# A change to a kernel

A Trainium2 kernel in Tile. Each change is traced through the code before it is run; then its result is given, and at the end why.

## The inputs

From the reference program:

~~~python
D_MODEL = 2048
BATCH = 1
SEQ = 256
DEPTH = 1
MLA_HEADS = 16
MLA_Q_RANK = 512
MLA_KV_RANK = 512
MLA_NOPE = 128
MLA_ROPE = 64
MLA_V = 128
MLA_QK_DIM = MLA_NOPE + MLA_ROPE
ROPE_THETA = 10000.0
FOX_HEADS = 16
FOX_HEAD_DIM = 128
FOX_FORGET_BIAS = 2.0
MLA_WIDTH = MLA_HEADS * MLA_V
FOX_WIDTH = FOX_HEADS * FOX_HEAD_DIM
MIX_WIDTH = MLA_WIDTH + FOX_WIDTH
Q_BLOCK = 128
PEER_HEADS = 8
PEER_QUERY_DIM = 256
PEER_HALF = PEER_QUERY_DIM // 2
PEER_N_KEYS = 128
PEER_N_EXPERTS = PEER_N_KEYS * PEER_N_KEYS
PEER_TOPK = 16
PEER_BLOCK = 128
NORM_EPS = 1e-6
IN_SPLIT_SIZES = (MLA_Q_RANK, MLA_KV_RANK, MLA_ROPE,
                  FOX_WIDTH, FOX_WIDTH, FOX_WIDTH, FOX_HEADS,
                  MLA_WIDTH, FOX_WIDTH)
IN_WIDTH = sum(IN_SPLIT_SIZES)
IN_SPLIT_POINTS = tuple(sum(IN_SPLIT_SIZES[:i + 1]) for i in range(len(IN_SPLIT_SIZES) - 1))
DEPTH_2 = 2
D_MIX = D_MODEL
A_HEADS = 4
A_HEAD_DIM = 128
A_QK_HALF = A_HEAD_DIM // 2
D_A = A_HEADS * A_HEAD_DIM
def setup_inputs(seed=0):
    out = dict(first_inputs(seed))
    for name, value in second_inputs(seed + 1).items():
        if name != "x":
            out[name + "_2"] = value
    return out
def setup_inputs(seed=0):
    import zlib
    import numpy as np
    out = dict(_drawn_inputs(seed))
    spreads = {}
    factors = {'mix_norm_g': 3.51,
     'b_gate': 6.904,
     'mla_q_latent_g': 7.251,
     'mla_kv_latent_g': 6.288,
     'mla_q_norm_g': 7.778,
     'mla_k_norm_g': 7.678,
     'fox_q_norm_g': 5.106,
     'fox_k_norm_g': 5.751,
     'diff_lambda_2': 6.771,
     'diff_head_gain_2': 30.409,
     'conv_b_2': 8.0,
     'conv_ln_g_2': 31.742,
     'conv_ln_b_2': 28.775}
    for name, (base, spread) in spreads.items():
        noise = np.random.default_rng([zlib.crc32(name.encode()), seed]).standard_normal(out[name].shape)
        drawn = base * np.exp(spread * noise) if base else spread * noise
        out[name] = __import__('jax').numpy.asarray(drawn.astype(out[name].dtype))
    for name, factor in factors.items():
        out[name] = (out[name] * factor).astype(out[name].dtype)
    return out
~~~

## The kernel

This version passes the check below. Parts that the changes do not touch are left out, as marked.

~~~python
import math
from contextlib import ExitStack
import numpy as np
import concourse.bass as bass
import concourse.tile as tile
from concourse import mybir
from concourse._compat import with_exitstack
F32 = mybir.dt.float32
F32R = mybir.dt.float32r
BF16 = mybir.dt.bfloat16
I32 = mybir.dt.int32
U32 = mybir.dt.uint32
AF = mybir.ActivationFunctionType
OP = mybir.AluOpType
AX = mybir.AxisListType
P, T, D, TB = 128, 256, 2048, 2
NEG = -1.0e30
PACE = 3.7
QT = 64
ALPHA = 4.0 ** 0.25
TWO_PI = 2.0 * math.pi
SHARED = {"rope": "k2", "pick": "k2", "ti": "k1"}
VEC = {}
# ... lines 24 to 28 left out
NVEC = _n
END = object()
class Task:
    def __init__(self, gen, after, at, apart, lane):
        self.gen, self.after, self.apart, self.lane = gen, [a for a in after if a is not None], apart, lane
        self.due = self.end = at + apart
        self.done = self.started = False
class Tasks:
    def __init__(self, apart, most):
        self.queue, self.apart, self.most, self.tick = [], apart, most, 0
        self.gap, self.free = [0, 0, 0, 0], [0, 0, 0, 0]
    def add(self, gen, after=(), apart=None, lane=0):
        t = Task(gen, list(after), self.tick, self.apart if apart is None else apart, lane)
        self.queue.append(t)
        return t
    def ready(self, t):
        return all(a.done and self.tick >= a.end for a in t.after) and self.tick >= t.due
    def step(self):
        self.tick += 1
        for lane in range(4):
            if self.tick < self.free[lane]:
                continue
            running = sum(t.started for t in self.queue if t.lane == lane)
            for t in self.queue:
                if t.lane != lane or (not t.started and running >= self.most) or not self.ready(t):
                    continue
                t.started = True
                self.free[lane] = max(self.free[lane], self.tick - 1) + self.gap[lane]
                wait = next(t.gen, END)
                if wait is END:
                    t.done, t.end = True, self.tick + t.apart
                    self.queue.remove(t)
                else:
                    t.due = max(t.due, self.tick - 1) + (t.apart if wait is None else wait)
                break
    def flush(self, tasks):
        for t in tasks:
            while not t.done:
                self.step()
class Job:
    def __init__(self, src, mm, pre=None, post=None, need=None, cols=2048, mid=None, by_token=False):
        self.src, self.mm, self.pre, self.post, self.need, self.cols, self.mid = src, mm, pre, post, need, cols, mid
        self.by_token = by_token
@with_exitstack
def hybrid_block_kernel(ctx: ExitStack, tc: tile.TileContext, a: dict, out: bass.AP):
    nc = tc.nc
    V, A, G, PE = nc.vector, nc.scalar, nc.gpsimd, nc.tensor
    const = ctx.enter_context(tc.tile_pool(name="const", bufs=1))
    res = ctx.enter_context(tc.tile_pool(name="res", bufs=1))
    wp = ctx.enter_context(tc.tile_pool(name="wp", bufs=4))
    s4p = ctx.enter_context(tc.tile_pool(name="s4p", bufs=16))
    s2p = ctx.enter_context(tc.tile_pool(name="s2p", bufs=7))
    smp = ctx.enter_context(tc.tile_pool(name="smp", bufs=24))
    accp = ctx.enter_context(tc.tile_pool(name="accp", bufs=4, space=bass.MemoryType.PSUM))
    sidep = ctx.enter_context(tc.tile_pool(name="sidep", bufs=4, space=bass.MemoryType.PSUM))
    dram = ctx.enter_context(tc.tile_pool(name="dram", bufs=1, space=bass.MemoryType.DRAM))
    ctx.enter_context(tc.manual_schedule())
    count = [0]
    def nm(s):
        count[0] += 1
        return f"{s}_{count[0]}"
    def s4(shape, dt=F32):
        return s4p.tile([P] + shape, dt, tag="s4", name=nm("s4"))
    def s2(shape, dt=F32):
        return s2p.tile([P] + shape, dt, tag="s2", name=nm("s2"))
    def small(n):
        t = smp.tile([P, 32], F32, tag="sm", name=nm("sm"))
        return t[:, 0:n]
    def kept(shape, dt=F32, name="kept", p=P):
        if name in SHARED:
            return const.tile([p] + shape, dt, name=nm(name), tag=SHARED[name], bufs=2)
        return const.tile([p] + shape, dt, name=nm(name))
    def acc():
        return accp.tile([P, 512], F32, tag="acc", name=nm("acc"))
    def side():
        return sidep.tile([P, 512], F32, tag="side", name=nm("side"))
    def row_bcast(src, off, n):
        return bass.AP(tensor=src.tensor, offset=src.offset + off, ap=[[0, P], [1, n]])
    X = res.tile([P, TB, D], F32, name="X")
# ... lines 108 to 112 left out
    def warm_up(n):
        ps = side()
        for _ in range(n):
            PE.matmul(ps, lhsT=warm[:, 0:P], rhs=warm, start=True, stop=True)
# ... lines 117 to 124 left out
    def vcol(name, i=0):
        return vec[:, VEC[name] + i:VEC[name] + i + 1]
    def copy_scaled(dst, src, scale):
        A.activation(out=dst, in_=src, func=AF.Copy, scale=scale)
    def rsqrt(src, n, scale, eps, post=1.0, between=()):
# ... lines 130 to 136 left out
        for _ in range(3):
# ... lines 138 to 145 left out
    def split(hi, lo, src):
        A.copy(out=hi, in_=src)
        V.tensor_tensor(out=lo, in0=src, in1=hi.bitcast(F32), op=OP.subtract)
    def split_scaled(hi, lo, src, scale):
        A.activation(out=hi, in_=src, func=AF.Copy, scale=scale)
        V.scalar_tensor_tensor(out=lo, in0=src, scalar=scale, in1=hi.bitcast(F32), op0=OP.mult, op1=OP.subtract)
    def split_rows(hi, lo, src, gain, k):
        for i in range(2):
            A.activation(out=hi[:, i, :], in_=src[:, i, :], func=AF.Copy, scale=vcol(gain, k + i))
        for i in range(2):
            V.scalar_tensor_tensor(out=lo[:, i, :], in0=src[:, i, :], scalar=vcol(gain, k + i),
                                   in1=hi[:, i, :].bitcast(F32), op0=OP.mult, op1=OP.subtract)
    def transposed(src_of, n):
        for c in range(0, n, 2):
            pt = side()
            pv = pt.rearrange("p (c t) -> p c t", c=2)
            for i in range(min(2, n - c)):
                for tb in range(TB):
                    PE.transpose(pv[:, i, tb * P:(tb + 1) * P], src_of(c + i, tb), ident)
            yield pv, c
    XT = {}
    def new_xt():
        XT["h"] = res.tile([P, 16, T], F32R, tag="xh", name=nm("xh"))
        XT["l"] = res.tile([P, 16, T], F32R, tag="xl", name=nm("xl"))
    def xt_chunk(kg, gain):
        xh, xl = XT["h"], XT["l"]
        for pv, c in transposed(lambda c, tb: X[:, tb, (kg * 4 + c) * P:(kg * 4 + c + 1) * P], 4):
            k = kg * 4 + c
            if gain is None:
                split(xh[:, k:k + 2, :], xl[:, k:k + 2, :], pv)
            else:
                split_rows(xh[:, k:k + 2, :], xl[:, k:k + 2, :], pv, gain, k)
    tasks = Tasks(4, 4)
    jobs = []
    def passes(ps, lh, ll, kc, wh, wl, start, stop, tbs, low=None):
        for tb in tbs:
            t = slice(tb * P, (tb + 1) * P)
            if low is not True:
                PE.matmul(ps[tb], lhsT=lh[:, kc, t], rhs=wh, start=start, stop=False)
                PE.matmul(ps[tb], lhsT=lh[:, kc, t], rhs=wl, start=False, stop=False)
            if low is not False:
                PE.matmul(ps[tb], lhsT=ll[:, kc, t], rhs=wh, start=False, stop=stop)
    def block_jobs(srcs, post, get=None, pre=None, need=None, mid=None, first_by_token=False, by_token=False,
                   own=None):
        st = {}
        n = len(srcs)
        for kg, src in enumerate(srcs):
            def mm(c, wh, wl, tbs, low=None, kg=kg):
                lh, ll = own(kg) if own else get() if get else (XT["h"], XT["l"])
                if kg == 0 and c == 0 and tbs[0] == 0 and not low:
                    st["ps"] = [acc(), acc()]
                kc = kg * 4 + c
                passes(st["ps"], lh, ll, c if own else kc, wh, wl, kc == 0, kc == 4 * n - 1, tbs, low)
            def at_end(*tb):
                post(st["ps"], *tb)
            jobs.append(Job(src, mm, pre=(lambda *tb, kg=kg: pre(kg, *tb)) if pre else None,
                            post=at_end if kg == n - 1 else None, need=need if kg == 0 else None,
                            mid=(lambda kg=kg: mid(kg)) if mid else None,
                            by_token=by_token or (first_by_token and kg == 0)))
    def add_jobs(srcs, get, need, first=None, after=None, last_by_token=False):
        for n, src in enumerate(srcs):
# ... lines 207 to 210 left out
                        V.tensor_tensor(out=X[:, tb, c], in0=X[:, tb, c], in1=ps[tb], op=OP.add)
                    else:
                        V.scalar_tensor_tensor(out=X[:, tb, c], in0=X[:, tb, c], scalar=first, in1=ps[tb],
                                               op0=OP.mult, op1=OP.add)
                if after:
                    after(n, *tbs)
            block_jobs([src], post, get=get, need=need, by_token=last_by_token and n == len(srcs) - 1)
    S = {}
    def start(kg):
        if kg == 0:
            new_xt()
            S["xss"] = small(8)
        xt_chunk(kg, "mix")
        if kg > 0:
            start_sums(kg)
    def start_sums(kg):
        junk = s2([512])
        for tb in range(TB):
            A.activation(out=junk, in_=X[:, tb, kg * 512:(kg + 1) * 512], func=AF.Square,
                         accum_out=S["xss"][:, 4 * tb + kg:4 * tb + kg + 1])
    def start_norm():
        rx = kept([TB], name="rx")
        tot = small(2)
        V.tensor_reduce(out=tot, in_=S["xss"].rearrange("p (b i) -> p b i", b=TB), axis=AX.X, op=OP.add)
        V.tensor_copy(out=rx, in_=rsqrt(tot, 2, 1.0 / D, 1e-6))
        S["rx"] = rx
    def rx(tb):
        return S["rx"][:, tb:tb + 1]
    def latent_post(name, gain):
        def post(ps):
            raw = s4([TB, 512])
            sq = s4([TB, 512])
            ss = small(2)
            for tb in range(TB):
                copy_scaled(raw[:, tb], ps[tb], rx(tb))
                A.activation(out=sq[:, tb], in_=ps[tb], func=AF.Square, scale=rx(tb), accum_out=ss[:, tb:tb + 1])
            r = kept([TB], name="rl")
            V.tensor_copy(out=r, in_=rsqrt(ss, 2, 1.0 / 512, 1e-6))
            S[name + "_r"] = r
            h, l = s4([4, T], F32R), s4([4, T], F32R)
            S[name] = (h, l)
            def work():
                for pv, c in transposed(lambda c, tb: raw[:, tb, c * P:(c + 1) * P], 4):
                    split_rows(h[:, c:c + 2, :], l[:, c:c + 2, :], pv, gain, c)
                yield END
            S[name + "_t"] = tasks.add(work())
        return post
    def rope_tables():
        posi = kept([TB], I32, "posi")
        G.dma_start(out=posi, in_=a["pos"])
        fr = s2([32])
        G.dma_start(out=fr, in_=row_bcast(a["freq"], 0, 32))
        gains = s2([2, 64])
        G.dma_start(out=gains.rearrange("p a b -> p (a b)"), in_=row_bcast(a["ropeg"], 0, 128))
        yield
        posf = small(TB)
        V.tensor_copy(out=posf, in_=posi)
        ang, k, r, c = (s2([TB, 32]) for _ in range(4))
        V.tensor_tensor(out=ang, in0=posf[:, :, None].to_broadcast([P, TB, 32]),
                        in1=fr[:, None, :].to_broadcast([P, TB, 32]), op=OP.mult)
        magic = 1.5 * 2.0 ** 23
        V.tensor_scalar(out=k, in0=ang, scalar1=1.0 / TWO_PI, scalar2=magic, op0=OP.mult, op1=OP.add)
        V.tensor_scalar(out=k, in0=k, scalar1=-magic, scalar2=None, op0=OP.add)
        c1 = 6.28125
        c2 = math.floor((TWO_PI - c1) * 2.0 ** 21) / 2.0 ** 21
        c3 = TWO_PI - c1 - c2
        V.scalar_tensor_tensor(out=r, in0=k, scalar=-c1, in1=ang, op0=OP.mult, op1=OP.add)
        V.scalar_tensor_tensor(out=r, in0=k, scalar=-c2, in1=r, op0=OP.mult, op1=OP.add)
        V.scalar_tensor_tensor(out=r, in0=k, scalar=-c3, in1=r, op0=OP.mult, op1=OP.add)
        V.tensor_scalar(out=r, in0=r, scalar1=3.1415925, scalar2=-3.1415925, op0=OP.min, op1=OP.max)
        A.activation(out=c, in_=r, func=AF.Sin, scale=0.5)
        A.activation(out=r, in_=r, func=AF.Sin)
        V.tensor_tensor(out=c, in0=c, in1=c, op=OP.mult)
        V.tensor_scalar(out=c, in0=c, scalar1=-2.0, scalar2=1.0, op0=OP.mult, op1=OP.add)
        tab = kept([2, 4, TB, 32], name="rope")
        for i in range(2):
            for j, (tr, h) in enumerate(((c, 0), (r, 1), (r, 0), (c, 1))):
                V.tensor_tensor(out=tab[:, i, j], in0=tr,
                                in1=gains[:, i, None, h * 32:(h + 1) * 32].to_broadcast([P, TB, 32]), op=OP.mult)
        S["rope"] = tab
        yield END
    def rotate(dst, src, which, nh):
        tab = S["rope"]
        t = s2([TB, nh, 32])
        x1, x2 = src[:, :, :, 0:32], src[:, :, :, 32:64]
        o1, o2 = dst[:, :, :, 0:32], dst[:, :, :, 32:64]
        def tb_(j):
            return tab[:, which, j][:, :, None, :].to_broadcast([P, TB, nh, 32])
        V.tensor_tensor(out=o1, in0=x1, in1=tb_(0), op=OP.mult)
        V.tensor_tensor(out=t, in0=x2, in1=tb_(1), op=OP.mult)
        V.tensor_tensor(out=o1, in0=o1, in1=t, op=OP.subtract)
        V.tensor_tensor(out=o2, in0=x1, in1=tb_(2), op=OP.mult)
        V.tensor_tensor(out=t, in0=x2, in1=tb_(3), op=OP.mult)
        V.tensor_tensor(out=o2, in0=o2, in1=t, op=OP.add)
    def small_job():
        st = {}
        def mm(part, wh, wl, tbs):
            if part == 0:
                st["ps"] = acc()[0:80, 0:T]
            ps = st["ps"]
            for c in range(4):
                kc = part * 4 + c
                h, l = wh[:, c * 80:(c + 1) * 80], wl[:, c * 80:(c + 1) * 80]
                PE.matmul(ps, lhsT=h, rhs=XT["h"][:, kc, :], start=kc == 0, stop=False)
                PE.matmul(ps, lhsT=h, rhs=XT["l"][:, kc, :], start=False, stop=False)
                PE.matmul(ps, lhsT=l, rhs=XT["h"][:, kc, :], start=False, stop=kc == 15)
        def post():
            kT = s2([T])
            A.copy(out=kT[0:80, :], in_=st["ps"])
            kp = kept([TB, 80], name="kp")
            def work():
                pt = side()
                for tb in range(TB):
                    PE.transpose(pt[:, tb * 80:(tb + 1) * 80], kT[0:80, tb * P:(tb + 1) * P], ident[0:80, 0:80])
                for tb in range(TB):
                    copy_scaled(kp[:, tb], pt[:, tb * 80:(tb + 1) * 80], rx(tb))
                yield END
            t = tasks.add(work())
            S["key_t"] = tasks.add(key_work(kp), [S["rope_t"], t])
            S["forget_t"] = tasks.add(forget_work(kp), [t])
        jobs.append(Job(a["wsm"], mm, post=post, cols=1280))
    def key_work(kp):
        ssk = kept([TB], name="ssk")
        sq = s2([TB, 64])
        V.tensor_tensor(out=sq, in0=kp[:, :, 0:64], in1=kp[:, :, 0:64], op=OP.mult)
        V.tensor_reduce(out=ssk, in_=sq, axis=AX.X, op=OP.add)
        kr = kept([TB, 1, 64], name="kr")
        rotate(kr, kp[:, :, None, 0:64], 1, 1)
        S["ssk"], S["kr"] = ssk, kr
        yield END
    def forget_work(kp):
        bf = s2([16])
        G.dma_start(out=bf, in_=row_bcast(a["bforget"], 0, 16))
        tri = s4([TB, T])
        G.dma_start(out=tri.rearrange("p b t -> p (b t)"), in_=a["cst"][:, 256:768])
        z, u, lf = s2([TB, 16]), s2([TB, 16]), s2([TB, 16])
        S["fd"] = dram.tile([16, T], F32, name="fd")
        yield
        V.tensor_tensor(out=z, in0=kp[:, :, 64:80], in1=bf[:, None, :].to_broadcast([P, TB, 16]), op=OP.add)
        A.activation(out=u, in_=z, func=AF.Abs)
        A.activation(out=u, in_=u, func=AF.Exp, scale=-1.0)
        A.activation(out=u, in_=u, func=AF.Ln, bias=1.0)
        V.scalar_tensor_tensor(out=lf, in0=z, scalar=0.0, in1=u, op0=OP.min, op1=OP.subtract)
        yield
        pf = side()[0:16, 0:T]
        for tb in range(TB):
            PE.matmul(pf, lhsT=lf[:, tb], rhs=tri[:, tb, :], start=tb == 0, stop=tb == TB - 1)
        F = s2([T])
        A.activation(out=F[0:16], in_=pf, func=AF.Copy, scale=-1.0)
        G.dma_start(out=S["fd"], in_=F[0:16])
        yield END
    def forget_bias(g):
        f, f0 = s4([4, T]), s2([4, P])
        G.dma_start(out=f.rearrange("p h t -> p (h t)"), in_=row_bcast(S["fd"], 4 * g * T, 4 * T))
        yield 8
        mask = causal[:, None, 0:P].to_broadcast([P, 4, P])
        V.tensor_tensor(out=f0, in0=f[:, :, 0:P], in1=mask, op=OP.add)
        V.tensor_tensor(out=f[:, :, P:T], in0=f[:, :, P:T], in1=mask, op=OP.add)
        S["fbias", g] = (f0, f)
        yield END
    def raw_of(ps, scales=None):
        raw = s4([TB, 512])
        for tb in range(TB):
            if scales is None:
                A.copy(out=raw[:, tb], in_=ps[tb])
            else:
                copy_scaled(raw[:, tb], ps[tb], scales(tb))
        return raw
    def head_sums(raw, nh, w):
        sq = s4([TB, nh, w])
        rv = raw.rearrange("p b (h d) -> p b h d", h=nh)
        A.activation(out=sq, in_=rv, func=AF.Square)
        ss = small(TB * nh)
        V.tensor_reduce(out=ss, in_=sq.rearrange("p b h d -> p (b h) d"), axis=AX.X, op=OP.add)
        return ss
    def scale_heads(raw, r, nh, w):
        rv = raw.rearrange("p b (h d) -> p b h d", h=nh)
        V.tensor_tensor(out=rv, in0=rv,
                        in1=r.rearrange("p (b h) -> p b h", b=TB)[:, :, :, None].to_broadcast([P, TB, nh, w]),
                        op=OP.mult)
    def exchange(src):
        gt = s4([TB, 4, 4, 32])
        mem = dram.tile([P, TB, 4, P], F32, name=nm("xm"))
        for tb in range(TB):
            V.transpose(out=gt[:, tb].rearrange("p q b c -> p b q c"), in_=src[:, tb])
        G.dma_start(out=mem, in_=gt.rearrange("p t q b c -> p t q (b c)"))
        back = src.rearrange("p t (i x) -> p t i x", i=4)
        for q in range(4):
            G.dma_start(out=back[32 * q:32 * q + 32], in_=mem[:, :, q].rearrange("(i r) t x -> r t i x", i=4))
        yield 12
        return back.rearrange("p t i (b c) -> p (t i) b c", b=4), gt.rearrange("p t q b c -> p (t q b c)")
    def by_32(dst):
        return dst.rearrange("p b (g c) -> p g b c", c=32)
    def to_heads(raw, *gains):
        back, free = yield from exchange(raw)
        dsts = [free.rearrange("p (h t) -> p h t", h=4)] + [s4([4, T]) for _ in gains[1:]]
        for dst, gain in zip(dsts, gains):
            copy_scaled(by_32(dst), back, gain)
        return dsts if len(dsts) > 1 else dsts[0]
    def fox_norm(key, raw, gain, post):
        def work():
            ss = head_sums(raw, 4, P)
            yield
            r = rsqrt(ss, 8, 1.0 / P, 1e-6, post)
            scale_heads(raw, r, 4, P)
            yield
            S[key] = yield from to_heads(raw, gain)
            yield END
        return work()
    def softmax_block(sc, b0, b1, sums):
        pr = s2([384])
        mx, nmax = small(2), small(2)
        parts = ((slice(0, 128), b0), (slice(128, 384), b1))
        for i, (c, bias) in enumerate(parts):
            V.tensor_tensor_reduce(out=pr[:, c], in0=sc[:, c], in1=bias, scale=1.0, scalar=-3.0e38, op0=OP.add,
                                   op1=OP.max, accum_out=mx[:, i:i + 1])
        V.tensor_scalar(out=nmax, in0=mx, scalar1=-1.0, scalar2=None, op0=OP.mult)
        for i, (c, bias) in enumerate(parts):
            A.activation(out=pr[:, c], in_=pr[:, c], func=AF.Exp, bias=nmax[:, i:i + 1],
                         accum_out=sums[:, i:i + 1])
        return pr
    def weights_transposed(pr):
        pt = side()
        for i in range(3):
            PE.transpose(pt[:, i * P:(i + 1) * P], pr[:, i * P:(i + 1) * P], ident)
        pts = s2([384])
        V.tensor_copy(out=pts, in_=pt[:, 0:384])
        return pts
    def values(pts, v, h):
        o = side()
        hs = slice(h * P, (h + 1) * P)
        PE.matmul(o[:, 0:128], lhsT=pts[:, 0:128], rhs=v[:, 0, hs], start=True, stop=True)
        PE.matmul(o[:, 128:256], lhsT=pts[:, 128:256], rhs=v[:, 0, hs], start=True, stop=False)
        PE.matmul(o[:, 128:256], lhsT=pts[:, 256:384], rhs=v[:, 1, hs], start=False, stop=True)
        return o
    def attention(parts, b0, b1, v, y, h):
        sc = side()
        qk(sc, parts)
        sums, rs = small(2), small(2)
        pr = softmax_block(sc, b0, b1, sums)
        V.reciprocal(out=rs, in_=sums)
        yield
        pts = weights_transposed(pr)
        yield
        o = values(pts, v, h)
        for tb in range(TB):
            V.tensor_scalar(out=y[:, tb, h * P:(h + 1) * P], in0=o[:, tb * P:(tb + 1) * P], scalar1=rs[:, tb:tb + 1],
                            scalar2=0.5, op0=OP.mult, op1=OP.mult)
        yield END
    def qk(sc, parts):
        for q0, k1, o0 in ((0, P, 0), (P, T, P)):
            for i, (q, k) in enumerate(parts):
                PE.matmul(sc[:, o0:o0 + k1], lhsT=q[:, q0:q0 + P], rhs=k[:, 0:k1], start=i == 0,
                          stop=i == len(parts) - 1)
    def fox_group(g):
        keys = {}
        def post_q(ps):
            raw = raw_of(ps, rx)
            keys["q"] = tasks.add(fox_norm(("fq", g), raw, vcol("fq"), 128 ** -0.5))
        def post_k(ps):
            raw = raw_of(ps, rx)
            keys["k"] = tasks.add(fox_norm(("fk", g), raw, vcol("fk"), 1.0))
            keys["f"] = tasks.add(forget_bias(g), [S["forget_t"]])
        def post_v(ps):
            v = raw_of(ps, rx)
            y = s4([TB, 512])
            S["yf", g] = y
            S["yf_t", g] = []
            def head(h):
                qT, kT = S["fq", g], S["fk", g]
                f0, f = S["fbias", g]
                yield from attention([(qT[:, h], kT[:, h])], f0[:, h], f[:, h], v, y, h)
            for h in range(4):
                S["yf_t", g].append(tasks.add(head(h), [keys["q"], keys["k"], keys["f"]]))
        w = a["win"]
        block_jobs([w[2 + g, k] for k in range(4)], post_q)
        block_jobs([w[6 + g, k] for k in range(4)], post_k)
        block_jobs([w[10 + g, k] for k in range(4)], post_v)
    def rope_q_jobs():
        ssr = kept([TB, 16], name="ssr")
        for b in range(2):
            def post(ps, b=b):
                r = S["cq_r"]
                raw = raw_of(ps, lambda tb: r[:, tb:tb + 1])
                def work():
                    sq = s4([TB, 8, 64])
                    rv = raw.rearrange("p b (h d) -> p b h d", h=8)
                    A.activation(out=sq, in_=rv, func=AF.Square)
                    V.tensor_reduce(out=ssr[:, :, 8 * b:8 * b + 8], in_=sq, axis=AX.X, op=OP.add)
                    yield
                    dst = s4([TB, 8, 64])
                    rotate(dst, rv, 0, 8)
                    S["qrot", b] = dst
                    S["ssr"] = ssr
                    yield END
                S["qrot_t", b] = tasks.add(work(), [S["rope_t"]])
            block_jobs([a["wqr"][b]], post, get=lambda: S["cq"], need=lambda: [S["cq_t"]])
    def mla_group(g):
        keys = {}
        def rope_T(src, apart):
            dst = s4([2, 2, T]) if apart else s2([2, T])
            sv = src.rearrange("p b h d -> p b (h d)")
            for pv, c in transposed(lambda c, tb: sv[:, tb, c * P:(c + 1) * P], 2):
                if not apart:
                    A.copy(out=dst, in_=pv)
                for i in range(2 if apart else 0):
                    copy_scaled(dst[:, :, i], pv, halves[:, i:i + 1])
            return dst
        def post_q(ps):
            r = S["cq_r"]
            raw = raw_of(ps, lambda tb: r[:, tb:tb + 1])
            def work():
                ss = head_sums(raw, 4, P)
                yield
                ssv = ss.rearrange("p (b h) -> p b h", b=TB)
                V.tensor_tensor(out=ssv, in0=ssv, in1=S["ssr"][:, :, 4 * g:4 * g + 4], op=OP.add)
                r = rsqrt(ss, 8, 1.0 / 192, 1e-6, 192 ** -0.5)
                scale_heads(raw, r, 4, P)
                qr = s2([TB, 4, 64])
                V.tensor_tensor(out=qr, in0=S["qrot", g // 2][:, :, 4 * (g % 2):4 * (g % 2) + 4, :],
                                in1=r.rearrange("p (b h) -> p b h", b=TB)[:, :, :, None].to_broadcast([P, TB, 4, 64]),
                                op=OP.mult)
                yield 9
                qr = rope_T(qr, False)
                S["mq", g] = ((yield from to_heads(raw, vcol("mq"))), qr)
                yield END
            keys["q"] = tasks.add(work(), [S["qrot_t", g // 2]])
        def post_k(ps):
            r = S["ckv_r"]
            raw = raw_of(ps, lambda tb: r[:, tb:tb + 1])
            def work():
                ss = head_sums(raw, 4, P)
                yield
                ssv = ss.rearrange("p (b h) -> p b h", b=TB)
                V.tensor_tensor(out=ssv, in0=ssv, in1=S["ssk"][:, :, None].to_broadcast([P, TB, 4]), op=OP.add)
                r = rsqrt(ss, 8, 1.0 / 192, 1e-6)
                scale_heads(raw, r, 4, P)
                kr = s2([TB, 4, 64])
                V.tensor_tensor(out=kr, in0=S["kr"].to_broadcast([P, TB, 4, 64]),
                                in1=r.rearrange("p (b h) -> p b h", b=TB)[:, :, :, None].to_broadcast([P, TB, 4, 64]),
                                op=OP.mult)
                yield 9
                kr = rope_T(kr, True)
                S["mk", g] = ((yield from to_heads(raw, vcol("mk"))), kr)
                yield END
            keys["k"] = tasks.add(work(), [S["key_t"]])
        def post_v(ps):
            r = S["ckv_r"]
            v = raw_of(ps, lambda tb: r[:, tb:tb + 1])
            y = s4([TB, 512])
            S["ym", g] = y
            S["ym_t", g] = []
            def head(h):
                (qT, qr), (kT, kr) = S["mq", g], S["mk", g]
                parts = [(qT[:, h], kT[:, h]), (qr[:, h // 2], kr[:, h // 2, h % 2])]
                yield from attention(parts, causal[:, 0:128], causal[:, 128:384], v, y, h)
            for h in range(4):
                S["ym_t", g].append(tasks.add(head(h), [keys["q"], keys["k"]]))
        block_jobs([a["wqn"][g]], post_q, get=lambda: S["cq"], need=lambda: [S["cq_t"]])
        block_jobs([a["wkn"][g]], post_k, get=lambda: S["ckv"], need=lambda: [S["ckv_t"]])
        block_jobs([a["wv"][g]], post_v, get=lambda: S["ckv"])
    def merged_task(key, m, scale=None):
        def work():
            back, _ = yield from exchange(m)
            h, l = s4([4, T], F32R), s4([4, T], F32R)
            S[key] = (h, l)
            if scale is None:
                split(by_32(h), by_32(l), back)
            else:
                for b in range(4):
                    split_scaled(by_32(h)[:, :, b], by_32(l)[:, :, b], back[:, :, b], scale)
            yield END
        S[key + ("t",)] = tasks.add(work(), apart=7, lane=1)
    def gate_jobs(kind, g):
        b = 14 + g + (4 if kind == "f" else 0)
        st = {}
        def pre(kg):
            if kg == 0:
                st["b"] = s2([512])
                G.dma_start(out=st["b"], in_=row_bcast(a["bgate"], (b - 14) * 512, 512))
        def post(ps):
            z = s4([TB, 512])
            for tb in range(TB):
                V.scalar_tensor_tensor(out=z[:, tb], in0=ps[tb], scalar=rx(tb), in1=st["b"], op0=OP.mult, op1=OP.add)
            A.activation(out=z, in_=z, func=AF.Tanh, scale=0.5)
            tasks.flush(S["y" + kind + "_t", g])
            y = S["y" + kind, g]
            V.scalar_tensor_tensor(out=z, in0=z, scalar=1.0, in1=y, op0=OP.add, op1=OP.mult)
            merged_task(("m" + kind, g), z)
        block_jobs([a["win"][b, k] for k in range(4)], post, pre=pre)
    def out_jobs(kind, g, after=None):
        key = ("m" + kind, g)
        kg = g + (4 if kind == "f" else 0)
        add_jobs([a["wout"][kg, n] for n in range(4)], lambda: S[key], lambda: [S[key + ("t",)]], after=after)
    def start_next(kg):
        if kg == 0:
            start_sums(0)
        if kg < 3:
            start(kg + 1)
        else:
            start_norm()
            S["rope_t"] = tasks.add(rope_tables())
    block_jobs([a["win"][0, k] for k in range(4)], latent_post("cq", "cq"), mid=start_next)
    block_jobs([a["win"][1, k] for k in range(4)], latent_post("ckv", "ckv"))
    small_job()
    fox_group(0)
    rope_q_jobs()
    mla_group(0)
    fox_group(1)
    mla_group(1)
    gate_jobs("m", 0)
    gate_jobs("f", 0)
    fox_group(2)
    out_jobs("m", 0)
    out_jobs("f", 0)
    mla_group(2)
    gate_jobs("m", 1)
    gate_jobs("f", 1)
    out_jobs("m", 1)
    fox_group(3)
    out_jobs("f", 1)
    jobs[-4].pre = lambda: S.update(clear_t=tasks.add(clear_tables(), apart=8, lane=1))
    mla_group(3)
    gate_jobs("m", 2)
    gate_jobs("f", 2)
    out_jobs("m", 2)
    out_jobs("f", 2)
    gate_jobs("m", 3)
    gate_jobs("f", 3)
    def ffn_chunk(n):
        if n == 0:
            new_xt()
            S["fss"] = kept([TB, 4], name="fss")
            S["chunk_t"] = {}
        sq = s2([512])
        for tb in range(TB):
            A.activation(out=sq, in_=X[:, tb, n * 512:(n + 1) * 512], func=AF.Square,
                         accum_out=S["fss"][:, tb, n:n + 1])
        def work():
            xt_chunk(n, "ffn")
            if n == 3:
                rf = kept([TB], name="rf")
                tot = small(TB)
                V.tensor_reduce(out=tot, in_=S["fss"], axis=AX.X, op=OP.add)
                V.tensor_copy(out=rf, in_=rsqrt(tot, 2, 1.0 / D, 1e-6))
                S["rf"] = rf
            yield END
        S["chunk_t"][n] = tasks.add(work(), apart=3, lane=1)
    def need_chunk(kg):
        tasks.flush([S["chunk_t"][kg]])
    def rf(tb):
        return S["rf"][:, tb:tb + 1]
    out_jobs("m", 3)
    out_jobs("f", 3, after=ffn_chunk)
    def keys_load():
        kk = [s4([8, 128]) for _ in range(2)]
        for i in range(2):
            G.dma_start(out=kk[i].rearrange("p a b -> p (a b)"), in_=a["keys"][:, i * 1024:(i + 1) * 1024])
        S["keys"] = kk
    def top8x2(vals, idx, src):
        rest = s2([src.shape[1]])
        V.max(out=vals[:, 0:8], in_=src)
        V.max_index(out=idx[:, 0:8], in_max=vals[:, 0:8], in_values=src)
        V.match_replace(out=rest, in_to_replace=vals[:, 0:8], in_values=src, imm_value=-3.0e38)
        V.max(out=vals[:, 8:16], in_=rest)
        V.max_index(out=idx[:, 8:16], in_max=vals[:, 8:16], in_values=rest)
    def peer_q_jobs():
        S["tv"] = [kept([8, 16], name="tv") for _ in range(TB)]
        S["tp"] = [kept([8, 16], U32, "tp") for _ in range(TB)]
        S["ti"] = [kept([2, 8, 16], name="ti") for _ in range(TB)]
        S["pick"] = [kept([2, 2, 8, 8], name="pick") for _ in range(TB)]
        S["gates_t"] = []
        for b in range(4):
            def post(ps, b=b):
                raw = raw_of(ps, rf)
                sc = s4([TB, 4, 128])
                def work():
                    qT = s4([4, T])
                    for pv, c in transposed(lambda c, tb: raw[:, tb, c * P:(c + 1) * P], 4):
                        A.copy(out=qT[:, c:c + 2, :], in_=pv)
                    yield
                    kk = S["keys"][b // 2]
                    for tb in range(TB):
                        pt = side()
                        for c in range(4):
                            PE.matmul(pt[:, c * P:(c + 1) * P], lhsT=qT[:, c, tb * P:(tb + 1) * P],
                                      rhs=kk[:, 4 * (b % 2) + c, :], start=True, stop=True)
                        A.copy(out=sc[:, tb], in_=pt.rearrange("p (c n) -> p c n", c=4))
                    yield END
                t = tasks.add(work(), apart=3)
                def top(tb, hh):
                    h = 2 * b + hh
                    v1 = small(32).rearrange("p (a b) -> p a b", a=2)
                    iu = small(32).bitcast(U32).rearrange("p (a b) -> p a b", a=2)
                    for half in range(2):
                        top8x2(v1[:, half], iu[:, half], sc[:, tb, 2 * hh + half])
                        if half == 0:
                            yield
                    V.tensor_copy(out=S["ti"][tb][:, :, h, :], in_=iu)
                    yield
                    cand = s2([16, 16])
                    V.tensor_tensor(out=cand, in0=v1[:, 0][:, :, None].to_broadcast([P, 16, 16]),
                                    in1=v1[:, 1][:, None, :].to_broadcast([P, 16, 16]), op=OP.add)
                    top8x2(S["tv"][tb][:, h], S["tp"][tb][:, h], cand.rearrange("p a b -> p (a b)"))
                    yield END
                rs = []
                for tb in range(TB):
                    ts = [tasks.add(top(tb, hh), [t], 1, 2) for hh in range(2)]
                    rs.append(tasks.add(route(tb, b), ts, 1, 2))
                S["gates_t"].append(tasks.add(scatter(b), rs + [S["clear_t"]], 1, 3))
            block_jobs([a["wpq"][b, k] for k in range(4)], post, pre=peer_pace if b == 0 else None)
    def route(tb, b):
        hs = slice(2 * b, 2 * b + 2)
        tv, tp, ti = S["tv"][tb][:, hs], S["tp"][tb][:, hs], S["ti"][tb][:, :, hs]
        pick = S["pick"][tb]
        gp = s2([2, 2, 16])
        gate, place = gp[:, 0], gp[:, 1]
        ab = s2([2, 2, 16], U32)
        V.tensor_tensor(out=gate, in0=tv, in1=tv[:, :, 0:1].to_broadcast([P, 2, 16]), op=OP.subtract)
        V.tensor_scalar(out=ab[:, 0], in0=tp, scalar1=4, scalar2=None, op0=OP.logical_shift_right)
        V.tensor_scalar(out=ab[:, 1], in0=tp, scalar1=15, scalar2=None, op0=OP.bitwise_and)
        A.activation(out=gate, in_=gate, func=AF.Exp)
        abf, ie = s2([2, 2, 16]), s2([2, 2, 16])
        V.tensor_copy(out=abf, in_=ab)
        yield
        sm, rs = small(2), small(2)
        V.tensor_reduce(out=sm, in_=gate, axis=AX.X, op=OP.add)
        V.reciprocal(out=rs, in_=sm)
        V.tensor_tensor(out=gate, in0=gate, in1=rs[:, :, None].to_broadcast([P, 2, 16]), op=OP.mult)
        for i in range(2):
            eq = s2([2, 16, 16])
            V.tensor_tensor(out=eq, in0=abf[:, i][:, :, :, None].to_broadcast([P, 2, 16, 16]),
                            in1=S["iota"][:, None, None, 0:16].to_broadcast([P, 2, 16, 16]), op=OP.is_equal)
            V.tensor_tensor(out=eq, in0=eq, in1=ti[:, i][:, :, None, :].to_broadcast([P, 2, 16, 16]), op=OP.mult)
            V.tensor_reduce(out=ie[:, i], in_=eq, axis=AX.X, op=OP.add)
            yield
        V.scalar_tensor_tensor(out=abf[:, 0], in0=ie[:, 0], scalar=32.0,
                               in1=S["lane"][:, None, :].to_broadcast([P, 2, 16]), op0=OP.mult, op1=OP.add)
        V.scalar_tensor_tensor(out=place, in0=ie[:, 1], scalar=float(P * QT), in1=abf[:, 0], op0=OP.mult, op1=OP.add)
        for to in range(2):
            for half in range(2):
                dst = pick[half * QT:(half + 1) * QT, to, :, hs]
                rows, ks = slice(to * QT, (to + 1) * QT), slice(8 * half, 8 * half + 8)
                V.tensor_copy(out=dst[:, 0], in_=gate[rows, :, ks])
                V.tensor_copy(out=dst[:, 1].bitcast(U32), in_=place[rows, :, ks])
        yield END
    def scatter(b):
        for h in (2 * b, 2 * b + 1):
            for k in range(8):
                for q, gd in enumerate(S["gd"]):
                    pick = S["pick"][q // 2][:, q % 2]
                    G.indirect_dma_start(
                        out=gd.rearrange("p i (n o) -> (p i n) o", o=1),
# ... lines 764 to 767 left out
    def clear_tables():
        S["gd"] = [dram.tile([P, 2, P * 32], F32, name=f"gd{q}") for q in range(T // QT)]
        for i in range(4):
            for gd in S["gd"]:
                nc.sync.dma_start(out=gd[:, i // 2, i % 2 * 2048:(i % 2 + 1) * 2048].rearrange("p (a b) -> p a b", a=8),
                                  in_=warm.bitcast(F32)[:, None, :].to_broadcast([P, 8, 256]))
                yield
        yield END
    def expert_in_jobs(g):
        def post(ps):
            ga = s4([TB, 512])
            for tb in range(TB):
                A.activation(out=ga[:, tb], in_=ps[tb], func=AF.Gelu, scale=rf(tb))
            gt = s4([TB, 4, 4, 32])
            S["ad", g] = dram.tile([P, TB, 4, P], F32, name=f"ad{g}")
            def work():
                for tb in range(TB):
                    V.transpose(out=gt[:, tb].rearrange("p q b c -> p b q c"), in_=ga[:, tb])
                    yield
                G.dma_start(out=S["ad", g], in_=gt.rearrange("p t q b c -> p t q (b c)"))
                yield END
            tasks.add(work(), (), 1)
        block_jobs([a["ut"][g, k] for k in range(4)], post)
    def weights_load(g):
        tasks.flush(S["gates_t"])
        aT, gg = s4([TB, 4, 4 * 32]), s4([T // QT, 2, 4 * 32])
        for q in range(4):
            G.dma_start(out=aT[32 * q:32 * q + 32],
                        in_=S["ad", g][:, :, q].rearrange("(i r) t x -> r t i x", i=4))
        for q, gd in enumerate(S["gd"]):
            G.dma_start(out=gg[:, q], in_=gd[:, :, g * 4 * 32:(g + 1) * 4 * 32])
        S["loaded", g] = (aT, gg)
    def weigh(g):
        def work():
            aT, gg = S["loaded", g]
            h, l = s4([4, T], F32R), s4([4, T], F32R)
            av = aT.rearrange("p t i x -> p (t i x)")
            V.tensor_tensor(out=av, in0=av, in1=gg.rearrange("p q i x -> p (q i x)"), op=OP.mult)
            hv, lv = (x.rearrange("p b (g c) -> p g b c", c=32) for x in (h, l))
            split(hv, lv, aT.rearrange("p t i (b c) -> p (t i) b c", b=4))
            S["W", g] = (h, l)
            yield END
        S["W_t", g] = tasks.add(work(), (), 1, 1)
    def expert_out_jobs(pair, after=None):
        gs = (2 * pair, 2 * pair + 1)
        n0 = len(jobs)
        for n in range(4):
            def post(ps, n=n):
                c = slice(n * 512, (n + 1) * 512)
                for tb in range(TB):
                    V.tensor_tensor(out=X[:, tb, c], in0=X[:, tb, c], in1=ps[tb], op=OP.add)
                if after:
                    after(n)
            block_jobs([a["pv"][g, n] for g in gs], post, own=lambda kg: S["W", gs[kg]],
                       need=lambda: [S["W_t", g] for g in gs])
        def prepare(at, pair):
            for i, g in enumerate((2 * pair, 2 * pair + 1)):
                jobs[at + i].pre = lambda g=g: weights_load(g)
                jobs[at + 3 + 2 * i].pre = lambda g=g: weigh(g)
# ... lines 827 to 830 left out
    def peer_pace(kg):
        if kg == 0:
            peer_start()
            tasks.gap[2], tasks.gap[3] = PACE, 6
        need_chunk(kg)
    peer_q_jobs()
    first_peer = len(jobs)
    def peer_start():
        iota, lane = kept([16], name="iota"), kept([16], name="lane")
        for dst, step, mul in ((iota, 1, 0), (lane, 0, 1)):
            G.iota(dst, pattern=[[step, 16]], base=0, channel_multiplier=mul,
                   allow_small_or_imprecise_dtypes=True)
        for i in range(1, 4):
            rows = slice(32 * i, 32 * i + 32)
            V.tensor_scalar(out=lane[rows], in0=lane[rows], scalar1=float(P * 32 * (i % 2) - 32 * i), scalar2=None,
                            op0=OP.add)
        S["iota"], S["lane"] = iota, lane
    for g in range(32):
        expert_in_jobs(g)
    jobs[first_peer - 12].pre = keys_load
    def x_chunk(n):
        if n == 0:
            new_xt()
            S["chunk_t"] = {}
        def work():
            xt_chunk(n, None)
            yield END
        S["chunk_t"][n] = tasks.add(work(), apart=3, lane=1)
    for pair in range(16):
        expert_out_jobs(pair, after=x_chunk if pair == 15 else None)
    def bias_tables():
# ... lines 862 to 869 left out
        scr = dram.tile([12, P * 384], F32, name="skew")
# ... lines 871 to 913 left out
    def lam_init(layer):
        return 0.8 - 0.6 * math.exp(-0.3 * layer)
    def head_bias(h):
        bt = S["bias"][h // 4][:, h % 4]
        return bt[:, 128:256], bt
    def layer(ly):
        w = a["w2"]
        L = {}
        def heads_post(name, *gains):
            def post(ps):
                raw = raw_of(ps)
                def work():
                    L[name] = yield from to_heads(raw, *gains)
                    yield END
                L[name + "_t"] = tasks.add(work(), apart=11)
            return post
        def silu_gate(ps, y, key, scale, tag):
            th = s4([TB, 512])
            for tb in range(TB):
                A.activation(out=th[:, tb], in_=ps[tb], func=AF.Tanh, scale=0.5)
                V.scalar_tensor_tensor(out=th[:, tb], in0=th[:, tb], scalar=1.0, in1=ps[tb], op0=OP.add, op1=OP.mult)
            tasks.flush(L[tag + "_t"])
            V.tensor_tensor(out=th, in0=th, in1=y(), op=OP.mult)
            merged_task((key, ly), th, scale)
        def diff_post(ps):
            v = raw_of(ps)
# ... lines 940 to 967 left out
            def norm():
                ss = head_sums(y, 4, P)
                yield
                r = rsqrt(ss, 8, 1.0 / P, 1e-5)
                scale_heads(y, r, 4, P)
                yield END
# ... lines 974 to 998 left out
        def conv_u(ps):
            L["cu"] = raw_of(ps)
        def conv_glu(ps):
# ... lines 1002 to 1007 left out
            for pad in pads:
                V.memset(pad[:, :, 0:30], 0.0)
            def work():
                for pv, c in transposed(lambda c, tb: u[:, tb, c * P:(c + 1) * P], 4):
                    A.activation(out=pads[c // 2][:, :, 30:286], in_=pv, func=AF.Copy, scale=0.5)
                yield
                cv = s4([4, T])
                for c in range(4):
                    pad = pads[c // 2][:, c % 2]
                    def tapw(k):
                        return vcol("dw", (ly * 4 + c) * 31 + k)
                    V.tensor_scalar(out=cv[:, c], in0=pad[:, 0:T], scalar1=tapw(0),
                                    scalar2=vcol("cb", ly * 4 + c), op0=OP.mult, op1=OP.add)
                    for k in range(1, 31):
                        V.scalar_tensor_tensor(out=cv[:, c], in0=pad[:, k:k + T], scalar=tapw(k), in1=cv[:, c],
                                               op0=OP.mult, op1=OP.add)
                        if k % 2 == 0:
                            yield 2.5
                yield
                hn = s4([TB, 512])
                st = small(24)
                sv = st.rearrange("p (b s) -> p b s", b=TB)
                for tb in range(TB):
                    pt = side()
                    for c in range(4):
                        PE.transpose(pt[:, c * P:(c + 1) * P], cv[:, c, tb * P:(tb + 1) * P], ident)
                    V.bn_stats(out=sv[:, tb, 0:6], in_=pt)
                    V.bn_aggr(out=sv[:, tb, 6:8], in_=sv[:, tb, 0:6])
                    A.copy(out=hn[:, tb], in_=pt)
                yield
                r = rsqrt(sv[:, :, 7], 2, 1.0, 1e-5)
                for tb in range(TB):
                    V.tensor_scalar(out=hn[:, tb], in0=hn[:, tb], scalar1=sv[:, tb, 6:7], scalar2=r[:, tb:tb + 1],
                                    op0=OP.subtract, op1=OP.mult)
                yield
                h, l = s4([4, T], F32R), s4([4, T], F32R)
                for pv, c in transposed(lambda c, tb: hn[:, tb, c * P:(c + 1) * P], 4):
                    z, th = s2([2, T]), s2([2, T])
                    for i in range(2):
                        j = ly * 4 + c + i
                        V.tensor_scalar(out=z[:, i], in0=pv[:, i], scalar1=vcol("cg", j), scalar2=vcol("cbeta", j),
                                        op0=OP.mult, op1=OP.add)
                    A.activation(out=th, in_=z, func=AF.Tanh, scale=0.5)
                    V.scalar_tensor_tensor(out=th, in0=th, scalar=1.0, in1=z, op0=OP.add, op1=OP.mult)
                    A.activation(out=h[:, c:c + 2], in_=th, func=AF.Copy, scale=0.5)
                    V.scalar_tensor_tensor(out=l[:, c:c + 2], in0=th, scalar=0.5, in1=h[:, c:c + 2].bitcast(F32),
                                           op0=OP.mult, op1=OP.subtract)
                L["cT"] = (h, l)
                yield END
            L["conv_t"] = tasks.add(work(), lane=2)
        def pw_post(ps):
            L["yc"] = raw_of(ps, lambda tb: 0.5)
            L["c_t"] = []
# ... lines 1061 to 1069 left out
        def blk(i, post, pre=None, first_by_token=False):
            block_jobs([w[ly, i, k] for k in range(4)], post, pre=pre, first_by_token=first_by_token)
# ... lines 1072 to 1085 left out
        blk(14, lambda ps: silu_gate(ps, lambda: L["yc"], "oc", None, "c"))
        def outs(kg, key, first=None, after=None):
            add_jobs([a["wo2"][ly, kg, n] for n in range(4)], lambda: S[key, ly], lambda: [S[key, ly, "t"]],
                     first=first, after=after, last_by_token=after is not None)
        outs(0, "oa", first=ALPHA)
# ... lines 1091 to 1109 left out
    def cols(n):
        return slice(n * 512, (n + 1) * 512)
    def centred(n, tb):
        xc = X[:, tb, cols(n)]
        V.scalar_tensor_tensor(out=xc, in0=xc, scalar=S["ln"][:, tb, 0:1], in1=S["gb", n][:, 0], op0=OP.subtract,
                               op1=OP.mult)
    def scaled(n, tb):
        xc = X[:, tb, cols(n)]
        V.scalar_tensor_tensor(out=xc, in0=xc, scalar=S["lnr", tb], in1=S["gb", n][:, 1], op0=OP.mult, op1=OP.add)
    def scaled_beside(n, tb):
        xc = X[:, tb, cols(n)]
        A.activation(out=xc, in_=xc, func=AF.Copy, scale=S["lnr", tb])
        G.tensor_tensor(out=xc, in0=xc, in1=S["gb", n][:, 1], op=OP.add)
# ... lines 1123 to 1134 left out
    def xt_block(tb):
        pt = side()
        pv = pt.rearrange("p (c t) -> p c t", c=4)
        for c in range(4):
            PE.transpose(pv[:, c, :], X[:, tb, c * P:(c + 1) * P], ident)
        h, l = (XT[k][:, 0:4, tb * P:(tb + 1) * P] for k in "hl")
        A.copy(out=h, in_=pv)
        return lambda: V.tensor_tensor(out=l, in0=pv, in1=h.bitcast(F32), op=OP.subtract)
    def norm_first(tb):
        S["rstd"] = rstd(tb)
        next(S["rstd"])
        if tb == 0:
            next(S["rstd"])
            centred(0, 0)
            next(S["rstd"])
            scaled(0, 0)
    def norm_chunk(n):
        for tb in range(TB):
            centred(n, tb)
        for tb in range(TB):
            scaled(n, tb)
# ... lines 1156 to 1173 left out
    def store(n, tb):
        nc.sync.dma_start(out=out[tb * P:(tb + 1) * P, cols(n)], in_=X[:, tb, cols(n)])
# ... lines 1176 to 1201 left out
    AHEAD, PIECES = 4, 7
    raws, parts = {}, {}
    def load(i, cuts=1):
        if i < len(jobs):
            n = jobs[i].cols // cuts
            raws[i] = wp.tile([P, 2048], F32, tag="raw", name=nm("raw"), bufs=AHEAD)
            for c in range(0, jobs[i].cols, n):
                nc.sync.dma_start(out=raws[i][:, c:c + n], in_=jobs[i].src[:, c:c + n])
    def convert(piece):
        i, q = divmod(piece, 4)
        if i < len(jobs):
            c = jobs[i].cols // 4
            h = wp.tile([P, 512], F32R, tag="hi", name=nm("hi"), bufs=PIECES + 1)
            l = wp.tile([P, 512], F32R, tag="lo", name=nm("lo"), bufs=PIECES + 1)
# ... lines 1216 to 1220 left out
    def load_x(n):
        c = slice(n * 512, (n + 1) * 512)
        nc.sync.dma_start(out=X[:, :, c], in_=a["x"][:, c].rearrange("(b p) d -> p b d", p=P))
# ... lines 1224 to 1234 left out
    def convert_to(n):
        while made[0] < n:
            convert(made[0])
            made[0] += 1
# ... lines 1239 to 1271 left out
def _tiles(w):
    k, n = w.shape
    return np.ascontiguousarray(
        w.reshape(k // 512, 4, P, n // 512, 512).transpose(3, 0, 2, 1, 4)).reshape(n // 512, k // 512, P, 2048)
def _rows(w):
    return np.ascontiguousarray(_tiles(w).swapaxes(0, 1))
def _columns(v):
    v = np.asarray(v)
    return np.ascontiguousarray(v.reshape(-1, P).T)
# ... lines 1281 to 1345 left out
def kernel(**inputs):
    import concourse.bacc as bacc
    from concourse.bass_utils import run_bass_kernel_spmd
    arr = _layout(inputs)
    nc = bacc.Bacc("TRN2", target_bir_lowering=False, num_devices=1)
    aps = {k: nc.dram_tensor(f"in_{k}_dram", v.shape, mybir.dt.from_np(v.dtype), kind="ExternalInput").ap()
           for k, v in arr.items()}
    out = nc.dram_tensor("out_0_dram", (T, D), F32, kind="ExternalOutput").ap()
# ... lines 1354 to 1358 left out
~~~

## The check

Each version is built for the chip and then run in the instruction-level simulator with its race detector on. The run must end, and the outputs must be finite and agree with the reference within bounds. A version can fail by a data race, a semaphore race, a deadlock, NaN or inf, wrong values, a read of memory that it has not written, or a refusal by the build. The simulator fills memory that was never written with NaN and refuses most reads of bytes that still belong to an earlier tile. Tile gives a tile its slot at its first write; tiles of one tag take their slots in the order in which the code first writes them, while other ready work may be reordered; a deadlock over slots is found when the kernel is built. The race detector takes semaphore waits and drains, with what follows from them, as order. Queue order serves between TensorE's matmuls and transposes, except in the row-tile case below; on another engine it does not order a compute instruction's write after an earlier compute instruction's read, whatever the distance. It also counts as data races, when nothing orders them, two engines on one PSUM bank and 32-partition quadrant, reads included; two matmuls from different row tiles of one tiling mode into one bank and quadrant; and two Pool instructions in which different Q7 cores both read or both write the same 16 partitions, the cores being counted from each operand's start partition. A wait on an engine's compute instruction covers its earlier compute instructions. Most reads of SBUF or PSUM bytes last written under another tensor's name are refused, padding included.

## Change 1, to the kernel above

~~~diff
--- before.py
+++ after.py
@@ -394,16 +394,16 @@
         for tb in range(TB):
             V.transpose(out=gt[:, tb].rearrange("p q b c -> p b q c"), in_=src[:, tb])
         G.dma_start(out=mem, in_=gt.rearrange("p t q b c -> p t q (b c)"))
-        back = src.rearrange("p t (i x) -> p t i x", i=4)
+        back = gt.rearrange("p t i b c -> p t i (b c)")
         for q in range(4):
             G.dma_start(out=back[32 * q:32 * q + 32], in_=mem[:, :, q].rearrange("(i r) t x -> r t i x", i=4))
         yield 12
-        return back.rearrange("p t i (b c) -> p (t i) b c", b=4), gt.rearrange("p t q b c -> p (t q b c)")
+        return back.rearrange("p t i (b c) -> p (t i) b c", b=4)
     def by_32(dst):
         return dst.rearrange("p b (g c) -> p g b c", c=32)
     def to_heads(raw, *gains):
-        back, free = yield from exchange(raw)
-        dsts = [free.rearrange("p (h t) -> p h t", h=4)] + [s4([4, T]) for _ in gains[1:]]
+        back = yield from exchange(raw)
+        dsts = [s4([4, T]) for _ in gains]
         for dst, gain in zip(dsts, gains):
             copy_scaled(by_32(dst), back, gain)
         return dsts if len(dsts) > 1 else dsts[0]
@@ -571,7 +571,7 @@
         block_jobs([a["wv"][g]], post_v, get=lambda: S["ckv"])
     def merged_task(key, m, scale=None):
         def work():
-            back, _ = yield from exchange(m)
+            back = yield from exchange(m)
             h, l = s4([4, T], F32R), s4([4, T], F32R)
             S[key] = (h, l)
             if scale is None:
@@ -580,7 +580,7 @@
                 for b in range(4):
                     split_scaled(by_32(h)[:, :, b], by_32(l)[:, :, b], back[:, :, b], scale)
             yield END
-        S[key + ("t",)] = tasks.add(work(), apart=7, lane=1)
+        S[key + ("t",)] = tasks.add(work(), apart=2, lane=1)
     def gate_jobs(kind, g):
         b = 14 + g + (4 if kind == "f" else 0)
         st = {}
~~~

### Trace

**Step 1, the hunks.**
- `exchange`: `back` becomes a view of `gt` (tag `s4`) instead of `src`, so the four return DMAs write `gt`. Only one value is returned.
- `to_heads`: takes that one value. Every destination is a fresh `s4([4, T])`; formerly the first was `gt` reused.
- `merged_task`, body: unpacks one value.
- `merged_task`, task: `apart=7` becomes `apart=2`, lane 1.

No PSUM bank or hand-written semaphore is touched. Tag `s4` has 16 slots.

**Step 2, shapes.** `gt = s4([TB, 4, 4, 32])` is [128, 2, 4, 4, 32], 1024 floats per partition. `gt.rearrange("p t i b c -> p t i (b c)")` gives [128, 2, 4, 128], the shape of the old `back`. For q=0, `back[0:32]` is [32, 2, 4, 128]; `mem[:, :, q].rearrange("(i r) t x -> r t i x", i=4)` is also [32, 2, 4, 128]. q=1 fills rows 32..63 and q=3 fills 96..127. All 128 rows and 1024 columns are written, so no stale transpose data survives. The return splits 128 into b=4, c=32, giving [128, 8, 4, 32] as before. Partitions stay in dim 0 on the SBUF side.

**Step 3, does a return DMA overwrite `gt` while the outgoing DMA reads it?** Both are issued from `G`, and the Trainium skill's DMA page says that one queue does not order two DMAs. The return DMA also reads `mem`, which the outgoing DMA writes, so it needs that DMA's full completion. Full completion means that every byte has been read from `gt` and has landed. Tile also tracks the write-after-read on `gt` and generates the wait. The V transposes precede the outgoing DMA through `gt` itself. This hazard is ordered twice.

**Step 4, does any printed reader still expect exchanged data in `src`?** In `to_heads`, `raw` is local to `fox_norm`, `post_q`, `post_k` and `heads_post`, and none reads it afterwards. In `merged_task`, `m` is `z` or `th`, both dropped after the call. `exchange` has two printed callers, both updated. Calls in the left-out lines of `diff_post` or `dil_post` cannot be judged.

**Step 5, new destinations.** `copy_scaled(by_32(dst), back, gain)` is a ScalarE activation from SBUF to SBUF in fp32, with shapes [128, 8, 4, 32] on both sides. `by_32` covers all of [4, T]: 8 groups of 32 for each of 4 heads. `qT[:, h]` is then [128, 256] under the new tile's name. With two gains there are two fresh tiles, and the list has two elements as before.

**Step 6, slots in `to_heads`.** Old: `src` and `gt` at the exchange, both through the 12-tick yield and at the copy, then one. New: `src` and `gt` at the transposes; only `gt` through the yield; `gt` and `dst` at the copy; then `dst`. The peak is 2 each way. With two gains it is 3 each way. The new form never holds more at any point.

**Step 7, slots in `merged_task`.** Old at the split: `src`, `h`, `l`. New: `gt`, `h`, `l`. Equal. But `apart=2` brings `h`, `l` about 5 ticks earlier, which holds one more slot in that window. Can it pass 16?

The job loop is left out; about 4 ticks per job is assumed. Near `gate_jobs("m", 0)`, mla_group(1) may still hold mq, mk, kr, v and ym1 (5). cq and ckv hold 4, the second qrot 1, yf1 1, yf0 1: 12. Adding `gt`, `h`, `l` gives 15. At gate f0, `z` replaces `gt`: 15, and yf0 then dies. The f0 exchange adds `gt` for 15.

In fox_group(2) at the v stage: 4 + 1 + ym1, yf1 + four merged tiles = 11, plus fq, fk, f, v, y = 16, which fits. The merges of m0 and f0 ended long before under either `apart`, so this count is unchanged. Gate 1 after mla_group(2) repeats the 15. The layer-2 totals rest partly on left-out lines.

**Step 8, does the shorter delay expose unfinished inputs?** `gate_jobs` writes `z` whole, flushes the `y` tasks and multiplies before `merged_task(...)`. `silu_gate` flushes `L[tag + "_t"]` and multiplies first too. `S[key]` is set within the task, and `need` names that task for `out_jobs`. An earlier start changes issue order only; data order comes from tracked dependencies. `m` is not written after the call.

**Step 9, neighbours.** PE and V receive no new kind of instruction. The A copies wait for the return DMAs through `gt`. No Pool compute pair appears, and no PSUM bank is read by an added instruction.

**Step 10, weighing.** The riskiest access is the return DMA into `gt`; it closes on its own read of `mem`, which the outgoing DMA must have finished writing. What remains is a slot deadlock from the earlier merge where the timing is not printed, but the counts found stay within 16. The forecast is that the version will pass.

Verdict before the run: it passes the check (chance of passing: 80 in 100).

### Result

The version passed the check. It also gave the right result on a Trainium2 chip.

## Why change 1 passed

A near version deadlocked:

~~~text
DeadlockException: Deadlock detected!
Tile s4_736_3045 (needed by I-3047, InstStreamTranspose from kernel.py::395) is waiting for a slot of tag 's4' of pool 's4p' (bufs=16); all of that tag's slots are held by s4_102_469, s4_103_470, s4_160_716, s4_161_717, s4_321_1428, s4_438_1838, s4_601_2518, s4_605_2531, s4_606_2534, s4_623_2602, s4_640_2670, s4_656_2738, s4_687_2862, s4_719_2975, s4_721_2983, s4_727_3012.
Tile raw_758_3117 (needed by I-3118, InstDMACopy from kernel.py::1210) is waiting for a slot of tag 'raw' of pool 'wp' (bufs=4); all of that tag's slots are held by raw_678_2816, raw_691_2875, raw_714_2951, raw_732_3029.
[cut]
~~~

From that version to this one:

~~~diff
--- before.py
+++ after.py
@@ -389,11 +389,11 @@
                         in1=r.rearrange("p (b h) -> p b h", b=TB)[:, :, :, None].to_broadcast([P, TB, nh, w]),
                         op=OP.mult)
-    def exchange(src, gt):
-        gt = gt.rearrange("p h t -> p (h t)").rearrange("p (t q b c) -> p t q b c", t=TB, q=4, b=4)
+    def exchange(src):
+        gt = s4([TB, 4, 4, 32])
         mem = dram.tile([P, TB, 4, P], F32, name=nm("xm"))
         for tb in range(TB):
             V.transpose(out=gt[:, tb].rearrange("p q b c -> p b q c"), in_=src[:, tb])
         G.dma_start(out=mem, in_=gt.rearrange("p t q b c -> p t q (b c)"))
-        back = src.rearrange("p t (i x) -> p t i x", i=4)
+        back = gt.rearrange("p t i b c -> p t i (b c)")
         for q in range(4):
             G.dma_start(out=back[32 * q:32 * q + 32], in_=mem[:, :, q].rearrange("(i r) t x -> r t i x", i=4))
@@ -403,6 +403,6 @@
         return dst.rearrange("p b (g c) -> p g b c", c=32)
     def to_heads(raw, *gains):
+        back = yield from exchange(raw)
         dsts = [s4([4, T]) for _ in gains]
-        back = yield from exchange(raw, dsts[0])
         for dst, gain in zip(dsts, gains):
             copy_scaled(by_32(dst), back, gain)
@@ -572,7 +572,6 @@
     def merged_task(key, m, scale=None):
         def work():
-            h = s4([4, T], F32R)
-            back = yield from exchange(m, h.bitcast(F32))
-            l = s4([4, T], F32R)
+            back = yield from exchange(m)
+            h, l = s4([4, T], F32R), s4([4, T], F32R)
             S[key] = (h, l)
             if scale is None:
~~~

The tightest resource is tag `s4`, 16 slots. A tile keeps its slot from first write to last use, so the choice of buffer for the return DMAs decides what is held over `yield 12`. With `back = gt.rearrange("p t i b c -> p t i (b c)")`, `src` has no use after the transposes. One tile, `gt`, spans the wait, and destinations take slots only at the copy or split.

The near version has `back = src.rearrange(...)` and passes `dsts[0]` or `h` as `gt`. Both `src` and the destination then stay held over the wait, one slot more per exchange in flight. Its message shows all 16 `s4` slots held while `s4_736_3045` waits at `InstStreamTranspose`, the first write of an exchange's `gt`. The wait for a `raw` slot beside it is likely a consequence. Likely `s4_102`/`s4_103` and `s4_160`/`s4_161` are the long-lived latent pairs; the message does not say which holders are exchange tiles.

The original `to_heads` also held `src` and `gt` over the wait. There `merged_task` wrote `h` only after the wait and started with `apart=7`. Which of these protected it is not run. Data order holds because the return DMAs read `mem`, which the outgoing DMA writes.

The trace in hindsight. The forecast was right. Step 6 decided it: "only `gt` through the yield", never more slots than before. Step 3 closed the overwrite of `gt` correctly.

Step 7 is false in "The f0 exchange adds `gt` for 15" as the peak there: on its own liveness, 11 others, m0's `h`, `l` and f0's `gt`, `h`, `l` make 16 at the f0 split. "Gate 1 after mla_group(2) repeats the 15" inherits this; the value is 16. The bound still holds, without the spare slot. The assumed 4 ticks per job was a guess.

Steps 4 and 7 left `diff_post`, `dil_post` and layer-2 totals open; the build and pass settle both doubts for this version.

To carry over. When an exchange's return buffer or a task's start delay changes, list which tiles of the tag stay live across the yield, and count the full pool at the later split as well as at the exchange.
